# A change to a kernel

A Trainium2 kernel in raw Bass. Each change is traced through the code before it is run; then its result is given, and at the end why.

## The inputs

From the reference program:

~~~python
D_MODEL = 1024
BATCH = 1
SEQ = 512
DEPTH = 1
DEC_BATCH = 8
DEC_SEQ = 8
PAST_LEN = 2048
PAGE_SIZE = 128
A_GROUPS = ((128, 1), (512, 4), (2048, 16))
A_N_GROUPS = 3
A_HEADS = 8
A_HEAD_DIM = 64
A_WIDTH = A_HEADS * A_HEAD_DIM
A_STEPS = 128
A_BLOCK = 128
B_CHUNK = 128
B_GROUPS = 8
B_WIDTH = D_MODEL
B_GROUP_DIM = B_WIDTH // B_GROUPS
MOE_GROUPS = 4
MOE_EXPERTS_PER_GROUP = 4
MOE_EXPERTS = MOE_GROUPS * MOE_EXPERTS_PER_GROUP
MOE_TOP_K = 2
MOE_HIDDEN = 512
EPS = 1e-6
IN_COLS = 3 * A_N_GROUPS * A_WIDTH + 2 * B_WIDTH + 2 * D_MODEL
kernel_name = 'hybrid_dilated_attn_sgu_hmoe_step'
_drawn_inputs = setup_inputs
def setup_inputs(seed: int = 0) -> dict:
    key = jax.random.key(seed)
    ks = iter(jax.random.split(key, 40))
    def nrm(shape, scale):
        return jax.random.normal(next(ks), shape, jnp.float32) * scale
    L, D = DEPTH, D_MODEL
    x_prompt = nrm((BATCH, SEQ, D), 1.0)
    x_sample = nrm((DEC_BATCH, DEC_SEQ, D), 1.0)
    cache_kv_w128 = nrm((L, DEC_BATCH, min(A_GROUPS[0][0], PAST_LEN), 2, A_HEADS, A_HEAD_DIM), 1.0)
    cache_kv_w512 = nrm((L, DEC_BATCH, min(A_GROUPS[1][0], PAST_LEN), 2, A_HEADS, A_HEAD_DIM), 1.0)
    cache_kv_w2048 = nrm((L, DEC_BATCH, min(A_GROUPS[2][0], PAST_LEN), 2, A_HEADS, A_HEAD_DIM), 1.0)
    c_prompt = nrm((BATCH, D), 1.0)
    c_sample = nrm((DEC_BATCH, D), 1.0)
    return {
        'x_prompt': x_prompt,
        'x_sample': x_sample,
        'cache_kv_w128': cache_kv_w128,
        'cache_kv_w512': cache_kv_w512,
        'cache_kv_w2048': cache_kv_w2048,
        'c_prompt': c_prompt,
        'c_sample': c_sample,
        'w_ada': nrm((L, D, 6 * D), 0.5 * D ** -0.5),
        'b_ada': nrm((L, 6 * D), 0.02),
        'norm1_g': 1.0 + nrm((L, D), 0.05),
        'norm2_g': 1.0 + nrm((L, D), 0.05),
        'w_in': nrm((L, D, IN_COLS), D ** -0.5),
        'sgu_ln_g': 1.0 + nrm((L, B_WIDTH), 0.05),
        'sgu_ln_b': nrm((L, B_WIDTH), 0.02),
        'sgu_w': jnp.tril(nrm((L, B_GROUPS, B_CHUNK, B_CHUNK), B_CHUNK ** -0.5)),
        'sgu_b': 1.0 + nrm((L, B_GROUPS, B_CHUNK), 0.1),
        'w_pa': nrm((L, A_WIDTH, D), A_WIDTH ** -0.5),
        'w_pb': nrm((L, B_WIDTH, D), B_WIDTH ** -0.5),
        'w_o': nrm((L, D, D), D ** -0.5),
        'w_route_group': nrm((L, D, MOE_GROUPS), D ** -0.5),
        'b_route_group': nrm((L, MOE_GROUPS), 0.01),
        'w_route_expert': nrm((L, MOE_GROUPS, D, MOE_EXPERTS_PER_GROUP), D ** -0.5),
        'b_route_expert': nrm((L, MOE_GROUPS, MOE_EXPERTS_PER_GROUP), 0.01),
        'w_gate': nrm((L, MOE_EXPERTS, D, MOE_HIDDEN), D ** -0.5),
        'w_up': nrm((L, MOE_EXPERTS, D, MOE_HIDDEN), D ** -0.5),
        'w_down': nrm((L, MOE_EXPERTS, MOE_HIDDEN, D), MOE_HIDDEN ** -0.5),
        'normf_g': 1.0 + nrm((D,), 0.05),
        'w_ada_final': nrm((D, 2 * D), 0.5 * D ** -0.5),
        'b_ada_final': nrm((2 * D,), 0.02),
    }
def setup_inputs(seed=0):
    import zlib
    import numpy as np
    out = dict(_drawn_inputs(seed))
    spreads = {}
    factors = {'cache_kv_w128': 5.943,
     'cache_kv_w512': 2.905,
     'norm2_g': 3.394,
     'sgu_ln_b': 2.753,
     'sgu_b': 4.274,
     'b_route_group': 8.0,
     'b_route_expert': 8.0,
     'cache_kv_w2048': 4.329}
    for name, (base, spread) in spreads.items():
        noise = np.random.default_rng([zlib.crc32(name.encode()), seed]).standard_normal(out[name].shape)
        drawn = base * np.exp(spread * noise) if base else spread * noise
        out[name] = __import__('jax').numpy.asarray(drawn.astype(out[name].dtype))
    for name, factor in factors.items():
        out[name] = (out[name] * factor).astype(out[name].dtype)
    return out
~~~

## The kernel

This version passes the check below. Parts that the changes do not touch are left out, as marked.

~~~python
from contextlib import ExitStack
import numpy as np
import concourse.bass as bass
from concourse import mybir
F32 = mybir.dt.float32
F32R = mybir.dt.float32r
U32 = mybir.dt.uint32
ALU = mybir.AluOpType
ACT = mybir.ActivationFunctionType
AX = mybir.AxisListType
P = 128
D = 1024
KD = D // P
SEQ, NB, NT = 512, 8, 8
NS = NB * NT
TILES = 5
ROWS = [P] * 4 + [NS]
TOK = SEQ + NS
H, DH = 8, 64
# ... lines 20 to 23 left out
CH = 512
E_ALL, FF = 16, 512
CAP = 128
EROWS = 640
EPS = 1e-6
NEG = -1e30
SLOTS = 4
SLOT = 4096
HALF = SLOT // 2
# ... lines 33 to 42 left out
    at = 0
# ... lines 44 to 50 left out
def slopes():
    n = 24
    return np.exp2(-8.0 * np.arange(1, n + 1, dtype=np.float32) / np.float32(n)).reshape(3, 8).astype(np.float32)
def constants():
    c = np.zeros((P, CONST_W), np.float32)
    def put(name, rows, a):
        c[:rows, CST[name][0]:CST[name][1]] = a
    i = np.arange(P)
    put("ident", P, np.eye(P))
# ... lines 60 to 62 left out
    r = np.arange(NS)
    put("dmask", NS, (r % H)[:, None] == np.arange(AW)[None, :] // DH)
    put("seltok", NS, (r // H)[:, None] == np.arange(NT)[None, :])
    sel = np.zeros((4, 32, P + NS))
    sel[:, 0, :P] = 1
    sel[:, 1 + r // NT, P + r] = 1
    put("selmod", P, sel.reshape(P, P + NS))
    put("rep", NT, np.arange(NT)[:, None] == (r % NT)[None, :])
    put("blkt", NS, (r // NT)[:, None] == (r // NT)[None, :])
    put("iota", P, np.arange(16)[None, :])
    put("ebase", P, np.arange(16)[None, :] * EROWS)
    put("valid", P, (i[:, None] + P * np.arange(TILES)[None, :]) < TOK)
# ... lines 75 to 81 stand in the diff
    return a.reshape(P, 4 * TILES).astype(np.uint32)
def prompt_bias():
    s = slopes()
    q, k = np.arange(P)[:, None], np.arange(P)[None, :]
    out = np.full((4, P, H, P), NEG, np.float32)
    for kind, g, dist, ok in ((0, 0, q + P - k, k >= q), (1, 0, q - k, k <= q), (2, 1, 4 * (q - k), k <= q),
                              (3, 2, 4 * (q - k), (k <= q) & ((q - k) % 4 == 0))):
        dist = dist.astype(np.float32)
        for hp in range(H):
            out[kind, :, hp][ok] = -(s[g, head_of(hp)] * dist)[ok]
    return out
def sample_bias():
    s = slopes()
    out = np.full((NB, NS, 3, KEYS), NEG, np.float32)
    for g, dil in enumerate(DILS):
        for t in range(NT):
            for h in range(H):
                row = t * H + h
                c = np.arange(STEPS)
                j = (t + WINS[g] - (c * dil + t % dil)) // dil
                ok = (j >= 0) & (j <= STEPS)
                out[:, row, g, :STEPS][:, ok] = -(s[g, h] * (dil * j).astype(np.float32))[ok]
                for n in range(t + 1):
                    if (t - n) % dil == 0:
                        for b in range(NB):
                            out[b, row, g, STEPS + b * NT + n] = -(s[g, h] * np.float32(t - n))
    return out
def copy_keys(tp, KT, kt_read):
    def copy(eng, unit, b, x):
# ... lines 111 to 114 left out
        src = tp.bank(u).rearrange("p (k n) -> p k n", k=4)
        if tp.users[u] == "act":
            unit.activation(KT[:, n % 3, :, :], src, ACT.Copy).then_inc(tp.done(u), 1)
        else:
            unit.tensor_copy(KT[:, n % 3, :, :], src).then_inc(tp.done(u), 1)
    return copy
class Ring:
    def __init__(self, banks, filled, emptied_act, emptied_dve):
        self.banks, self.filled = banks, filled
# ... lines 124 to 136 left out
    def wait_filled(self, eng, m):
        eng.wait_ge(self.filled, m + 1)
    def done(self, m):
        return self.emptied[self.users[m]]
def build(nc, t, out):
    ctx = ExitStack()
    with ctx:
        def sem(name):
            return ctx.enter_context(nc.semaphore(name))
        def dram(name, shape, dt=F32):
            return nc.dram_tensor(name, shape, dt, kind="Internal").ap()
        ring_w = SLOTS * SLOT
        HT0 = ring_w
        MIX0 = HT0 + 2 * KD * TOK
        WK0 = MIX0 + TILES * D
# ... lines 152 to 154 left out
        arena = ctx.enter_context(nc.sbuf_tensor("arena", [P, STAT0 + 672], F32))
        cst = ctx.enter_context(nc.sbuf_tensor("cst", [P, CONST_W], F32))
        kept, stat = arena[:, KEPT0:STAT0], arena[:, STAT0:STAT0 + 672]
        psum = ctx.enter_context(nc.psum_tensor("psum", [P, 8, CH], F32))
# ... lines 159 to 169 left out
        def at(start, *shape):
            return shaped(arena[:, start:start + int(np.prod(shape))], shape)
        laid = {}
        def part(start, *shape):
            n = int(np.prod(shape))
            if (start, n) not in laid:
                laid[start, n] = nc.alloc_sbuf_tensor_at(f"part_{start}_{n}", [P, n], F32R, offset=base + 4 * start)
# ... lines 177 to 179 left out
        def slot(n):
            return at((n % SLOTS) * SLOT, SLOT)
        def half_slot(n):
            first = (n % SLOTS) * SLOT
            return at(first, 4, CH), *parts(first + HALF, first, 4, CH)
        hT, hT_lo = parts(HT0, HT0 + KD * TOK, KD, TOK)
        mix = at(MIX0, TILES, D)
# ... lines 187 to 190 left out
        mod = at(WK0, 3, 2, D)
        gain1 = at(WK0 + 4096, D)
        lng, lnb = at(WK0 + 5120, D), at(WK0 + 6144, D)
        x0 = at(WK0 + 7168, TILES, D)
        obT, obT_lo = parts(WK0, KEPT0, KD, TOK)
# ... lines 196 to 198 left out
        crow = at(MIX0, D)
        modrow = at(MIX0 + 1024, CH)
        modbias = at(MIX0 + 2048, CH)
        junk1 = at(MIX0 + 3072, D)
# ... lines 203 to 221 left out
        gain = at(WK0 + 6144, D)
        sga = at(WK0 + 7168, TILES, D)
# ... lines 224 to 226 left out
        hrow = at(MIX0, TILES, D)
        junk = at(KEPT0 + 6 * CH, D)
        h2T = at(HT0, KD, TOK)
# ... lines 230 to 238 left out
        slot_u = stat[:, 580:584].bitcast(U32).rearrange("p (b n) -> p b n", b=2)
        dest_u = stat[:, 584:588].bitcast(U32).rearrange("p (b n) -> p b n", b=2)
        RT0 = KEPT0 + 6 * CH + D
# ... lines 242 to 246 left out
        sc5, id5, e1m, e2m = (rt(260 + 5 * n, TILES) for n in range(4))
        pick, m1, m2, mask, place = (rt(280 + 80 * n, TILES, 16) for n in range(5))
        rowf = rt(680, 2, TILES)
        tmp5 = rt(690, TILES, 4, 4)
        MOE_SLOTS = 6
        TAIL0 = MOE_SLOTS * SLOT
        xg = at(TAIL0, 2, D)
        yb = at(TAIL0 + 2 * D, 2, D)
        acT, acT_lo = parts(TAIL0 + 4 * D, TAIL0 + 4 * D + CH, 4, P)
        sg, ac = at(TAIL0 + 5 * D, CH), at(TAIL0 + 5 * D + CH, CH)
        xgT, xgT_lo = parts(KEPT0, KEPT0 + 2 * D, 2, KD, P)
        def expert_half(n):
            first = n * SLOT
            return at(first, 4, CH), *parts(first + HALF, first, 4, CH)
        yg = at(0, TILES, 2, D)
        junk_end = at(TILES * 2 * D, D)
        sgubT, sgubTs = stat[:, 640:648], stat[:, 648:656]
        ss, rs, lnr = stat[:, 152:157], stat[:, 160:165], stat[:, 168:173]
        bns = stat[:, 176:236].rearrange("p (i n) -> p i n", i=TILES)
        mv = stat[:, 240:250].rearrange("p (i n) -> p i n", i=TILES)
        nmin = stat[:, 176:208].rearrange("p (i h) -> p i h", i=4)
        fw, fd = (stat[:, a:a + 96].rearrange("p (i g h) -> p i g h", i=4, g=3) for a in (312, 408))
        KV_OUTS = [4, 4 + 10, 4 + 10 + 10]
        const_in, x_in, c_in = sem("const_in"), sem("x_in"), sem("c_in")
        slot_in = [sem(f"slot_in{i}") for i in range(SLOTS)]
        mm_filled, mm_act, mm_dve = sem("mm_filled"), sem("mm_act"), sem("mm_dve")
        tp_filled, tp_act, tp_dve = sem("tp_filled"), sem("tp_act"), sem("tp_dve")
        act_step, dve_step, pool_step = sem("act_step"), sem("dve_step"), sem("pool_step")
        silu_done = sem("silu_done")
        hi_done, lo_done = sem("hi_done"), sem("lo_done")
        turned_hi = sem("turned_hi")
        row_out, mod_in = sem("row_out"), sem("mod_in")
        ada_read, ada_out = sem("ada_read"), sem("ada_out")
        rowbias_in = [sem(f"rowbias_in{n}") for n in range(2)]
        q_zero, gain_used = sem("q_zero"), sem("gain_used")
        bias_zero, mix_out, mix_back = sem("bias_zero"), sem("mix_out"), sem("mix_back")
        bias_in, rowbias_zero = sem("bias_in"), sem("rowbias_zero")
        o_out = [sem(f"o_out{i}") for i in range(2)]
        stat_set = sem("stat_set")
        gain_in, sq_done, var_done, sqrt_done, hn_done = (sem(n) for n in (
            "gain_in", "sq_done", "var_done", "sqrt_done", "hn_done"))
        sgu_in, ln_in, lnvar, lnsqrt, vn_done, vout = (sem(n) for n in (
            "sgu_in", "ln_in", "lnvar", "lnsqrt", "vn_done", "vout"))
        sb_in = [sem(f"sb_in{i}") for i in range(2)]
        q_spread, kt_read, s_max, s_exp, p_ready = (sem(n) for n in (
            "q_spread", "kt_read", "s_max", "s_exp", "p_ready"))
        def pair(name):
            return [sem(f"{name}{n}") for n in range(2)]
        half_in = [sem(f"half_in{n}") for n in range(MOE_SLOTS)]
# ... lines 296 to 303 stand in the diff
        pool_turn, all_loaded = sem("pool_turn"), sem("all_loaded")
        x1_in, x1_done, h2_done, rt_in, rt_exp_in, rt_exp, mask_done, rows_done, zero_out, tok_out = (
            sem(n) for n in ("x1_in", "x1_done", "h2_done", "rt_in", "rt_exp_in", "rt_exp", "mask_done", "rows_done",
                             "zero_out", "tok_out"))
        hn_scaled, vn_scaled, h2_scaled, y_scaled = (sem(n) for n in ("hn_scaled", "vn_scaled", "h2_scaled", "y_scaled"))
        y1_scaled = sem("y1_scaled")
        sq2, var2, sqrt2 = sem("sq2"), sem("var2"), sem("sqrt2")
        h2_out = sem("h2_out")
        kv_out, abias_in, scored, exped, oin_in, lse_dif, lse_exp, oc_done = (
            sem(n) for n in ("kv_out", "abias_in", "scored", "exped",
                             "oin_in", "lse_dif", "lse_exp", "oc_done"))
        mm = Ring([psum[:, b, :] for b in range(5)], mm_filled, mm_act, mm_dve)
        ada_bank = psum[:, 5, :]
        tp = Ring([psum[:, b, :] for b in (6, 7)], tp_filled, tp_act, tp_dve)
# ... lines 318 to 370 left out
        modp, mods = dram("modp", (2, 3 * D)), dram("mods", (2, NS, 3 * D))
        mixd = dram("mixd", (TOK, D))
        h2d = dram("h2d", (TOK, D))
        yd = dram("yd", (2 * TOK + CAP, D))
        slots_d = dram("slots_d", (E_ALL * EROWS + CAP, 2), U32)
# ... lines 376 to 386 left out
        def put(name, last, *srcs):
            S0.setdefault(name, []).extend(range(len(stream), len(stream) + len(srcs)))
            stream.extend(srcs)
            slot_last.extend(last)
            split.extend([False] * len(srcs))
        def put_chunks(name, last, w, js, between=None):
            for j, pair_ in zip(js, last):
# ... lines 394 to 400 left out
        def tile_by_tile(name):
            last = projected(name, 2)
            return [(last[0][1],) * 2, last[1]]
        def put_ada(G, count):
            w, _, col = ada[G]
            for _ in range(count):
# ... lines 407 to 414 left out
        for g in range(3):
            for j, x in enumerate("qkw"):
# ... lines 417 to 422 left out
        def kv_slots(b, kv, last):
            put(f"{'KV'[kv]}{b}", last, [(slice(0, 1), keys_of(b, kv, 0)), (slice(1, 5), keys_of(b, kv, 1))],
# ... lines 425 to 436 left out
        N_SLOTS = len(stream)
        slot_total, totals = [], [0] * SLOTS
        for n, src in enumerate(stream):
            totals[n % SLOTS] += 16 * (len(src) if isinstance(src, list) else 1)
            slot_total.append(totals[n % SLOTS])
        halves_to = [sum(split[:n + 1]) for n in range(N_SLOTS)]
# ... lines 443 to 448 left out
        PAIRS = E_ALL // 2
        def rounds_of(eng):
            tp.wait_emptied(eng, tp.first["pos"])
            return eng.value_load(rounds_u[0:1, 0:1], min_val=1, max_val=EROWS // CAP)
        def prime(eng, *sems):
            for s in sems:
                eng.sem_inc(s, 1)
        block = ctx.enter_context(nc.Block())
        def wait_slot_read(eng, n):
            last = slot_last[n]
            if isinstance(last, tuple):
                eng.wait_ge(ada_read, last[1] + 1)
            else:
                eng.wait_ge(mm_filled, last + 1)
        def store_rows(eng, G):
            eng.wait_ge(ada_out, G + 1)
            for j in range(4):
                r, at_ = 4 * (G - 1) + j, 32 * j
                cols = slice((r % 6) * CH, (r % 6 + 1) * CH)
                eng.dma_start(modp[r // 6:r // 6 + 1, cols], row_a[at_:at_ + 1, :]).then_inc(row_out, 16)
                eng.dma_start(mods[r // 6].rearrange("(b t) n -> b t n", t=NT)[:, :, cols],
                              row_a[at_ + 1:at_ + 9, :].unsqueeze(1).to_broadcast([NB, NT, CH])).then_inc(row_out, 16)
        @block.sync
        def _(sp):
            for n, src in enumerate(stream):
                if n >= SLOTS:
                    wait_slot_read(sp, n - SLOTS)
                if split[n]:
                    sp.dma_start(half_slot(n)[0], src).then_inc(slot_in[n % SLOTS], 16)
                else:
                    for part_, a in src if isinstance(src, list) else [(slice(0, src.shape[1]), src)]:
                        dst = slot(n).rearrange("p (k n) -> p k n", n=a.shape[-1])[:, part_, :]
                        sp.dma_start(dst, a).then_inc(slot_in[n % SLOTS], 16)
                for G in range(1, 4):
# ... lines 483 to 512 stand in the diff
            pool.dma_start(crow[0:1, :], t["c_prompt"]).then_inc(c_in, 16)
            pool.dma_start(crow[1:1 + NB, :], t["c_sample"]).then_inc(c_in, 16)
            pool.dma_start(cst[:, :], t["consts"]).then_inc(const_in, 16)
            pool.dma_start(x0[:, 0:4, :], t["x_prompt"][0].rearrange("(i p) d -> p i d", p=P)).then_inc(x_in, 16)
            pool.dma_start(x0[0:NS, 4, :], t["x_sample"].rearrange("b t d -> (b t) d")).then_inc(x_in, 16)
            pool.dma_start(gain1, t["norm1_g"].partition_broadcast(P)).then_inc(gain_in, 16)
            def load_biases(dst, G, signal):
                _, b, col = ada[G]
                for j in range(4):
                    c0 = col * ADA_COLS + j * CH
                    pool.dma_start(dst[32 * j:32 * j + 9, :], b[c0:c0 + CH].rearrange("(a n) -> a n", a=1
                                                                                     ).partition_broadcast(9)
# ... lines 525 to 532 left out
            def load_modulation(norm):
                pool.wait_ge(row_out, 32 * (8, 12)[norm])
                for v, which in enumerate((2, 0, 1)):
                    cols = slice(v * D, (v + 1) * D)
# ... lines 537 to 548 left out
            def add_shift(i, x, shift, scaled, done):
                n = ROWS[i]
                pool.wait_ge(scaled, i + 1)
                nc.gpsimd.tensor_tensor(x[0:n, :], x[0:n, :], shift[0:n, :], ALU.add).then_inc(done, 1)
# ... lines 553 to 562 left out
            for g in range(3):
# ... lines 564 to 577 left out
                for part, src in ((0, kn), (1, vn)):
                    for i in range(4):
# ... lines 580 to 582 left out
                        pool.dma_start(rows[:, part * AW:(part + 1) * AW], src[:, i, :]).then_inc(kv_out, 16)
# ... lines 584 to 608 left out
            pool.dma_start(mix[0:NS, 4, :], mixd[SEQ:TOK]).then_inc(mix_back, 16)
# ... lines 610 to 620 left out
            for k in range(2):
                for i in range(TILES):
                    n = ROWS[i]
                    pool.indirect_dma_start(slots_d, bass.IndirectOffsetOnAxis(ap=row_u[0:n, k, i:i + 1], axis=0),
                                            tok_u[0:n, k, i, :], None).then_inc(tok_out, 16)
            pool.wait_ge(tok_out, 16 * 2 * TILES)
            pool.wait_ge(h2_out, 16 * TILES)
            rounds = rounds_of(pool)
            def waited():
                pool.sem_inc(pool_turn, 1)
            def fetch(it, par, turned):
                row = ((it % PAIRS) * 2 + par) * EROWS + (it // PAIRS) * CAP
                pool.dma_start(slot_u[:, par, :], slots_d[bass.ds(row, CAP), :]).then_inc(idx_in[par], 16)
                pool.wait_ge(idx_in[par], it * 16 + 16)
                if turned is not None:
# ... lines 636 to 652 stand in the diff
            fetch(0, 1, None)
            load_modulation(1)
            with pool.Fori(0, rounds * PAIRS) as it:
                for par in range(2):
                    pool.wait_ge(xg_in[par], it * 16 + 16)
                    fetch(it + 1, par, it * 4 + 2 * par + 2)
                    scatter(it, par)
            for par in range(2):
                pool.wait_ge(xg_in[par], rounds * (PAIRS * 16) + 16)
                pool.wait_ge(y_out[par], rounds * (PAIRS * 16) + 16)
            waited()
            def load_outputs(i):
                n = ROWS[i]
                pool.dma_start(yg[0:n, i, :, :], yd[2 * i * P:2 * (i * P + n), :].rearrange("(p k) n -> p k n", k=2)
# ... lines 667 to 680 left out
        def _(pe):
            used = [0]
            def slot_wait(n):
                pe.wait_ge(slot_in[n % SLOTS], slot_total[n])
            def transposes(first, u, n, pieces):
                tp.wait_empty(pe, first + u)
                bank = tp.bank(first + u)
                for k, a in enumerate(pieces):
# ... lines 689 to 694 left out
            def three_passes(out_, hi, lo, w_hi, w_lo, start, stop):
                nc.tensor.matmul(out_, hi, w_hi, start=start, stop=False)
                nc.tensor.matmul(out_, hi, w_lo, start=False, stop=False)
                last_product[0] = nc.tensor.matmul(out_, lo, w_hi, start=False, stop=stop)
            def tally(signal):
                last_product[0].then_inc(signal, 1)
# ... lines 701 to 716 left out
            def half_product(name, lhs, j, g, half, i):
                n = S0[name][2 * j + half]
                half_wait(n)
                _, w_hi, w_lo = half_slot(n)
# ... lines 721 to 723 left out
                for k in range(4):
                    hi, lo = ((x[:, 4 * half + k, SEQ:TOK] if i == 4 else perm(x[:, 4 * half + k, :], g, i))
                              for x in lhs)
                    three_passes(mm.bank(m)[0:ROWS[i], :], hi, lo, w_hi[:, k, :], w_lo[:, k, :],
                                 half == 0 and k == 0, half == 1 and k == 3)
                if half == 1:
                    tally(mm_filled)
            def turn_and_project(turned, src, name, lhs, ready):
                for i in range(TILES + 1):
                    if i < TILES:
                        ready(i)
                        for half in range(2):
                            transposes(tp.first[turned], 2 * i + half, ROWS[i],
                                       [src[0:ROWS[i], i, (4 * half + k) * P:(4 * half + k + 1) * P] for k in range(4)])
# ... lines 738 to 796 left out
            def tile_scores(g, i, keys):
                for kk, kt in enumerate(keys):
# ... lines 799 to 807 left out
            def tile_values(g, i, keys):
# ... lines 809 to 818 left out
                for hp in range(H):
# ... lines 820 to 822 left out
                    for kk, kt in enumerate(keys):
# ... lines 824 to 827 left out
            for g in range(3):
# ... lines 829 to 831 left out
                for j, src in enumerate((qn, kn)):
                    mm.wait_emptied(pe, mm.first[f"{'qk'[j]}{g}"] + TILES - 1)
                    for i in range(TILES):
                        transposes(tp.first[f"qk{g}"], TILES * j + i, ROWS[i],
                                   [src[0:ROWS[i], i, k * P:(k + 1) * P] for k in range(4)])
# ... lines 837 to 962 left out
            for i in range(TILES + 1):
                for e in range(min(i, TILES - 1) + 1 if i < TILES else TILES):
                    own_tile = e == i
                    last = e == min(i, TILES - 1)
                    ins = nc.tensor.matmul(tp.bank(m)[:, 16 * i:16 * i + 16], c_("before") if own_tile else c_("ones"),
                                           mask[:, e, :], start=(e == 0), stop=last)
            ins.then_inc(tp_filled, 1)
            rounds = rounds_of(pe)
            X, GATE, UP, AT, Y = (psum[:, 0, :], psum[:, 1, :]), psum[:, 2, :], psum[:, 3, :], psum[:, 4, :], (
                psum[:, 5, :], psum[:, 6, :])
            ident = c_("ident")
            mm.wait_emptied(pe, len(mm.users) - 1)
            tp.wait_emptied(pe, len(tp.users) - 1)
            def turn_tokens(par, n, it, c):
                if c == 0:
                    pe.wait_ge(xg_in[par], it * 16 + 16)
                if n is not None:
                    pe.wait_ge(x_lo, n * 2 + c - 1)
                for k in range(4):
# ... lines 982 to 1000 stand in the diff
                    ins = nc.tensor.transpose(AT[:, k * P:(k + 1) * P], ac[:, k * P:(k + 1) * P], ident)
                ins.then_inc(at_filled, 1)
            def down(n, split_to):
# ... lines 1004 to 1026 stand in the diff
            def own(ins):
                steps[0] += 1
                ins.then_inc(act_step, 1)
                act.wait_ge(act_step, steps[0])
            def empty(ring, m, dst, n, func, scale=1.0, cols=CH, src=None):
                ring.wait_filled(act, m)
                nc.scalar.activation(dst, ring.bank(m)[0:n, 0:cols] if src is None else src, func,
                                     scale=scale).then_inc(ring.done(m), 1)
            parted = [0]
            def split_to(last):
                for n in range(parted[0], min(last + 1, N_SLOTS)):
                    if split[n]:
                        raw, hi, _ = half_slot(n)
                        act.wait_ge(slot_in[n % SLOTS], slot_total[n])
                        nc.scalar.activation(hi, raw, ACT.Copy).then_inc(hi_done, 1)
                    parted[0] = n + 1
            def turn_hi(first, u, n, dst):
                tp.wait_filled(act, first + u)
                nc.scalar.activation(dst, tp.bank(first + u)[:, 0:4 * n].rearrange("p (k n) -> p k n", k=4),
                                     ACT.Copy).then_inc(turned_hi, 1)
            def turn_in(first, u, n, dst):
                m = first + u
                empty(tp, m, dst, P, ACT.Copy, src=tp.bank(m)[:, 0:4 * n].rearrange("p (k n) -> p k n", k=4))
# ... lines 1050 to 1062 left out
            for s in range(2):
                w = (P, NS)[s]
                for j in range(2):
                    m = mm.first[f"shift{s}"] + j
                    empty(mm, m, mod[0:w, 0, s, j * CH:(j + 1) * CH], w, ACT.Copy)
            split_to(S0["v"][3])
# ... lines 1069 to 1072 left out
            for j in range(2):
                split_to(S0["v"][3] + 2 * j)
# ... lines 1075 to 1077 left out
            split_to(S0["u"][3])
            act.wait_ge(lnvar, 1)
            nc.scalar.activation(lnr, lnr, ACT.Sqrt).then_inc(lnsqrt, 1)
            for j in range(2):
                split_to(S0["u"][3] + 2 * j)
# ... lines 1083 to 1086 left out
            for j in range(2):
                split_to(S0["gb"][3] + 2 * j)
# ... lines 1089 to 1096 left out
            split_to(S0["q0"][1])
            def copy_q(g):
                for i in range(TILES):
                    n = ROWS[i]
                    if i == 2:
                        split_to(S0[f"k{g}"][0])
                    empty(mm, mm.first[f"q{g}"] + i, qn[0:n, i, :], n, ACT.Copy, scale=DH ** -0.5)
# ... lines 1104 to 1117 left out
            for g in range(3):
                split_to(S0[f"k{g}"][1])
                split_to(S0[f"w{g}"][1])
                if g:
                    act.wait_ge(kv_out, 16 * KV_OUTS[g - 1])
                for i in range(TILES):
# ... lines 1124 to 1126 left out
                    ins = nc.scalar.activation(vn[:, i, :] if i < 4 else vs[0:NS, g, :], mm.bank(m)[0:n, :], ACT.Copy)
                    ins.then_inc(mm.done(m), 1)
                for j, (dst, keep) in enumerate(((qT, qTs), (kT, kTs))):
# ... lines 1130 to 1134 left out
                for i in range(1, 4):
                    turned(*tiles[i - 1])
                    if i == 2 and g < 2:
                        split_to(S0[f"q{g + 1}"][1])
# ... lines 1139 to 1146 left out
            for b in range(NB + 2):
                if b == NB:
                    split_to(S0["ga0"][1])
# ... lines 1150 to 1153 left out
                if b >= 2:
                    u = tp.first[f"ot{b - 2}"]
                    tp.wait_filled(act, u)
                    nc.scalar.activation(oT[:, :, SEQ + (b - 2) * NT:SEQ + (b - 1) * NT],
                                         tp.bank(u)[:, 0:4 * NT].rearrange("p (j n) -> p j n", j=4),
                                         ACT.Copy).then_inc(tp_act, 1)
# ... lines 1160 to 1169 left out
                if b == NB:
                    split_to(S0["ga1"][1])
# ... lines 1172 to 1175 left out
            split_to(S0["pa"][0])
            sigmoid_a(1)
            split_to(S0["wo"][2])
# ... lines 1179 to 1182 left out
            split_to(S0["wo"][3])
# ... lines 1184 to 1202 left out
            rounds = rounds_of(act)
            def high(at_, loads):
                raw, hi, _ = expert_half(at_)
                act.wait_ge(half_in[at_], loads)
                nc.scalar.activation(hi, raw, ACT.Copy).then_inc(e_hi, 1)
            def tokens_high(par, n, c):
                act.wait_ge(x_filled, n * 2 + c + 1 if n is not None else c + 1)
                nc.scalar.activation(xgT[:, par, 4 * c:4 * c + 4, :],
                                     psum[:, c, :].rearrange("p (k n) -> p k n", k=4), ACT.Copy).then_inc(x_hi, 1)
            def hidden_high(n):
                act.wait_ge(at_filled, n + 1)
                nc.scalar.activation(acT, psum[:, 4, :].rearrange("p (k n) -> p k n", k=4), ACT.Copy).then_inc(at_hi, 1)
            def silu(n):
# ... lines 1216 to 1241 stand in the diff
                    n = ROWS[i]
                    act.wait_ge(yg_in[i % 2], 16 * (i // 2 + 1))
                    nc.scalar.activation(yg[0:n, i, 0, :], yg[0:n, i, 0, :], ACT.Copy,
                                         scale=w1[0:n, i:i + 1]).then_inc(y1_scaled, 1)
                if i:
                    n = ROWS[i - 1]
                    act.wait_ge(x2_done, i)
                    if i > 1:
                        act.wait_ge(sq3, i - 1)
                    nc.scalar.activation(junk_end[0:n, :], x1[0:n, i - 1, :], ACT.Square,
                                         accum_out=ss[0:n, i - 1:i]).then_inc(sq3, 1)
# ... lines 1253 to 1255 left out
        def _(dve):
# ... lines 1257 to 1263 left out
            def split_to(last):
                for n in range(parted[0], min(last + 1, N_SLOTS)):
# ... lines 1266 to 1287 left out
            V.tensor_scalar(rs, ss, 1.0 / D, EPS, ALU.mult, ALU.add).then_inc(var_done, 1)
# ... lines 1289 to 1303 left out
            for i in range(TILES):
# ... lines 1305 to 1309 left out
                if i < 2:
                    split_to(S0["v"][i])
            turn_tile_lo("h", TILES - 1, hT, hT_lo)
            split_to(S0["u"][1])
# ... lines 1314 to 1321 left out
            split_to(S0["u"][3])
# ... lines 1323 to 1347 left out
            split_to(S0["gb"][3])
# ... lines 1349 to 1362 left out
            for j in range(2):
                split_to((S0["pb"][3], S0["q0"][1])[j])
# ... lines 1365 to 1396 left out
            split_to(S0["k0"][1])
            dve.wait_ge(mix_out, 16 * TILES)
            for g in range(3):
                split_to(S0[f"k{g}"][1])
                if g:
                    dve.wait_ge(kv_out, 16 * KV_OUTS[g - 1])
                for i in range(TILES):
                    n = ROWS[i]
                    m = mm.first[f"k{g}"] + i
                    if i == 2:
                        split_to(S0[f"w{g}"][0])
                    mm.wait_filled(dve, m)
                    V.tensor_copy(kn[0:n, i, :], mm.bank(m)[0:n, :]).then_inc(mm_dve, 1)
                split_to(S0[f"w{g}"][1])
# ... lines 1411 to 1413 left out
                for i in range(1, 4):
                    add_bias(*GT[4 * g + i])
                    if i == 2 and g < 2:
                        split_to(S0[f"q{g + 1}"][1])
                    copy_out(g, i - 1)
                    if i == 3 and g < 2:
                        split_to(S0[f"k{g + 1}"][0])
# ... lines 1421 to 1476 left out
            for b in range(NB + 1):
                if b == NB:
                    split_to(S0["ga0"][1])
# ... lines 1480 to 1503 left out
                if b == NB:
                    place_exponentials(NB - 1)
                    split_to(S0["ga1"][1])
# ... lines 1507 to 1525 left out
            split_to(S0["wo"][1])
# ... lines 1527 to 1548 left out
            def variance(i):
                dve.wait_ge(sq2, i + 1)
                V.tensor_scalar(rs[:, i:i + 1], ss[:, i:i + 1], 1.0 / D, EPS, ALU.mult, ALU.add).then_inc(var2, 1)
# ... lines 1552 to 1557 left out
            for j in range(2):
                split_to(S0["wo"][3])
# ... lines 1560 to 1627 left out
            own(V.tensor_scalar(sc5, c_("iota")[:, 0:TILES], float(CAP), rounds_f, ALU.mult, ALU.is_lt))
# ... lines 1629 to 1631 left out
            for k, mk in enumerate((m1, m2)):
                own(V.tensor_tensor(pick, place, mk, ALU.mult))
                own(V.tensor_reduce(rowf[:, k, :], pick, AX.X, ALU.add))
            V.tensor_copy(row_u, rowf).then_inc(rows_done, 1)
            rounds = rounds_of(dve)
            def low(at_, made):
                raw, hi, lo = expert_half(at_)
                dve.wait_ge(e_hi, made)
                V.tensor_tensor(lo, raw, hi, ALU.subtract).then_inc(e_lo, 1)
            def tokens_low(par, n, c):
                dve.wait_ge(x_hi, n * 2 + c + 1 if n is not None else c + 1)
                V.tensor_tensor(xgT_lo[:, par, 4 * c:4 * c + 4, :], psum[:, c, :].rearrange("p (k n) -> p k n", k=4),
                                xgT[:, par, 4 * c:4 * c + 4, :], ALU.subtract).then_inc(x_lo, 1)
            def hidden_low(n):
                dve.wait_ge(at_hi, n + 1)
# ... lines 1647 to 1677 stand in the diff
                y1, y2 = yg[0:n, i, 0, :], yg[0:n, i, 1, :]
                x = x1[0:n, i, :]
                dve.wait_ge(y1_scaled, i + 1)
                own(V.scalar_tensor_tensor(out=y1, in0=y2, scalar=w2[0:n, i:i + 1], in1=y1, op0=ALU.mult, op1=ALU.add))
                own(V.tensor_tensor(y1, y1, mod[0:n, 2, s, :], ALU.mult))
                V.tensor_tensor(x, x, y1, ALU.add).then_inc(x2_done, 1)
            def last_norm(i):
                n, s = ROWS[i], i // 4
                x = x1[0:n, i, :]
                dve.wait_ge(sqrt3, i + 1)
                own(V.reciprocal(rs[0:n, i:i + 1], rs[0:n, i:i + 1]))
                V.scalar_tensor_tensor(out=x, in0=x, scalar=rs[0:n, i:i + 1], in1=mod[0:n, 1, s, :],
                                       op0=ALU.mult, op1=ALU.mult).then_inc(y_scaled, 1)
            for i in range(TILES + 1):
# ... lines 1692 to 1695 left out
                if i < TILES:
                    n = ROWS[i]
                    dve.wait_ge(sq3, i + 1)
                    V.tensor_scalar(rs[0:n, i:i + 1], ss[0:n, i:i + 1], 1.0 / D, EPS, ALU.mult, ALU.add).then_inc(var3, 1)
_INS = ["x_prompt", "x_sample", "cache_kv_w128", "cache_kv_w512", "cache_kv_w2048", "c_prompt", "c_sample", "w_ada",
        "b_ada", "norm1_g", "norm2_g", "w_in", "sgu_ln_g", "sgu_ln_b", "sgu_w", "sgu_b", "w_pa", "w_pb", "w_o",
        "w_route_group", "b_route_group", "w_route_expert", "b_route_expert", "w_gate", "w_up", "w_down", "normf_g",
        "w_ada_final", "b_ada_final"]
_OUTS = [(1, SEQ, D), (NB, NT, D)] + [(1, 1, min(w, SEQ), 2, H, DH) for w in WINS] + [(1, NB, NT, 2, H, DH)] * 3 + [
    (1, NB, NT, D)]
def kernel(**inputs):
# ... lines 1707 to 1718 left out
    outs = [nc.dram_tensor(f"out_{i}_dram", s, _mybir.dt.float32, kind="ExternalOutput").ap() for i, s in enumerate(_OUTS)]
# ... lines 1720 to 1725 left out
    return tuple(r.results[0][f"out_{i}_dram"] for i in range(len(_OUTS)))
~~~

## The check

Each version is built for the chip and then run in the instruction-level simulator with its race detector on. The run must end, and the outputs must be finite and agree with the reference within bounds. A version can fail by a data race, a semaphore race, a deadlock, NaN or inf, wrong values, a read of memory that it has not written, or a refusal by the build. The simulator fills memory that was never written with NaN and refuses most reads of bytes that still belong to an earlier tile. The race detector takes semaphore waits and drains, with what follows from them, as order. Queue order serves between TensorE's matmuls and transposes, except in the row-tile case below; on another engine it does not order a compute instruction's write after an earlier compute instruction's read, whatever the distance. It also counts as data races, when nothing orders them, two engines on one PSUM bank and 32-partition quadrant, reads included; two matmuls from different row tiles of one tiling mode into one bank and quadrant; and two Pool instructions in which different Q7 cores both read or both write the same 16 partitions, the cores being counted from each operand's start partition. A wait on an engine's compute instruction covers its earlier compute instructions. Most reads of SBUF or PSUM bytes last written under another tensor's name are refused, padding included.

## Change 1, to the kernel above

~~~diff
--- before.py
+++ after.py
@@ -75,7 +75,7 @@
     return c
 def empty_slots():
     row = np.arange(E_ALL * EROWS + CAP, dtype=np.uint32)
-    return np.stack([0 * row, 2 * TOK + row % CAP], axis=1).astype(np.uint32)
+    return np.stack([0 * row + TOK, 0 * row + 2 * TOK], axis=1).astype(np.uint32)
 def token_places():
     tok = np.arange(P)[:, None] + P * np.arange(TILES)[None, :]
     a = np.stack([np.stack([tok, 2 * tok + k], axis=-1) for k in range(2)], axis=1)
@@ -296,8 +296,8 @@
         idx_in, xg_in, dest_in, y_out = pair("idx_in"), pair("xg_in"), pair("dest_in"), pair("y_out")
         x_filled, x_hi, x_lo, gate_read, gate_filled, sg_done, up_read, up_filled, ac_done = (sem(n) for n in (
             "x_filled", "x_hi", "x_lo", "gate_read", "gate_filled", "sg_done", "up_read", "up_filled", "ac_done"))
-        at_filled, at_hi, at_lo, y0_filled, y1_filled, y_act, y_dve, e_hi, e_lo = (sem(n) for n in (
-            "at_filled", "at_hi", "at_lo", "y0_filled", "y1_filled", "y_act", "y_dve", "e_hi", "e_lo"))
+        at_filled, at_hi, at_lo, y0_filled, y1_filled, y0_out, y1_out, e_hi, e_lo = (sem(n) for n in (
+            "at_filled", "at_hi", "at_lo", "y0_filled", "y1_filled", "y0_out", "y1_out", "e_hi", "e_lo"))
         sq3, var3, sqrt3, y_done, y_final = (sem(n) for n in ("sq3", "var3", "sqrt3", "y_done", "y_final"))
         yg_in = pair("yg_in")
         x2_done = sem("x2_done")
@@ -483,30 +483,30 @@
                     if n == S0[f"ada{G}"][-1] + SLOTS + 1:
                         store_rows(sp, G)
             def load(w, e, at_, h):
-                src = w[bass.ds(e, 1)] if at_ < 4 else w[bass.ds(e, 1), :, h * CH:(h + 1) * CH]
+                pair, odd = e
+                src = w.rearrange("(a b) m n -> a b m n", b=2)[bass.ds(pair, 1), odd]
+                src = src if at_ < 4 else src[:, :, h * CH:(h + 1) * CH]
                 src = src.rearrange("a (k p) n -> p (a k) n", p=P)
                 src = src[:, 4 * h:4 * h + 4, :] if at_ < 4 else src
                 sp.dma_start(expert_half(at_ + h)[0], src).then_inc(half_in[at_ + h], 16)
-            for h in range(2):
-                last = max(n for n in range(N_SLOTS) if n % SLOTS == h)
+            for at_ in range(4):
+                last = max(n for n in range(N_SLOTS) if n % SLOTS == at_)
                 wait_slot_read(sp, last)
-                load(t["w_gate"][0], 0, 0, h)
-            for n in range(N_SLOTS - SLOTS, N_SLOTS):
-                wait_slot_read(sp, n)
+                load(t[("w_gate", "w_up")[at_ // 2]][0], (0, 0), at_ - at_ % 2, at_ % 2)
             rounds = rounds_of(sp)
             with sp.Fori(0, rounds * PAIRS) as it:
                 def pair_loads(w, at_, read, n, e):
                     for h in range(2):
                         sp.wait_ge(read[h], n)
                         load(w, e, at_, h)
-                e = (it % PAIRS) * 2
                 for par in range(2):
                     n = it * 2 + par
-                    pair_loads(t["w_up"][0], 2, (up_read, up_filled), n + 1, e + par)
-                    pair_loads(t["w_down"][0], 4, (y0_filled, y1_filled), n + 1, e + par)
-                    pair_loads(t["w_gate"][0], 0, (gate_read, gate_filled), n + 1, e + 1 if par == 0 else ((it + 1) % PAIRS) * 2)
-            for h in range(2):
-                sp.wait_ge(half_in[h], rounds * (32 * PAIRS) + 16)
+                    after = (it % PAIRS, 1) if par == 0 else ((it + 1) % PAIRS, 0)
+                    pair_loads(t["w_gate"][0], 0, (gate_read, gate_filled), n + 1, after)
+                    pair_loads(t["w_down"][0], 4, (y0_filled, y1_filled), n + 1, (it % PAIRS, par))
+                    pair_loads(t["w_up"][0], 2, (up_read, up_filled), n + 1, after)
+            for at_ in range(4):
+                sp.wait_ge(half_in[at_], rounds * (32 * PAIRS) + 16)
             sp.sem_inc(all_loaded, 1)
         @block.gpsimd
         def _(pool):
@@ -636,17 +636,18 @@
                     pool.wait_ge(x_filled, turned)
                 waited()
                 pool.indirect_dma_start(xg[:, par, :], None, h2d, bass.IndirectOffsetOnAxis(
-                    ap=slot_u[:, par, 0:1], axis=0)).then_inc(xg_in[par], 16)
+                    ap=slot_u[:, par, 0:1], axis=0), bounds_check=TOK - 1, oob_is_err=False).then_inc(xg_in[par], 16)
             def scatter(it, par):
                 row = ((it % PAIRS) * 2 + par) * EROWS + (it // PAIRS) * CAP
                 pool.dma_start(dest_u[:, par, :], slots_d[bass.ds(row, CAP), :]).then_inc(dest_in[par], 16)
                 pool.wait_ge(dest_in[par], it * 16 + 16)
-                pool.wait_ge(y_act, it * 2 + par + 2)
-                pool.wait_ge(y_dve, it * 2 + par + 2)
+                pool.wait_ge(y0_out, it * 2 + par + 2)
+                pool.wait_ge(y1_out, it * 2 + par + 2)
                 pool.wait_ge(y_out[1 - par], it * 16 + 16 if par == 0 else it * 16 + 32)
                 waited()
                 pool.indirect_dma_start(yd, bass.IndirectOffsetOnAxis(ap=dest_u[:, par, 1:2], axis=0),
-                                        yb[:, par, :], None).then_inc(y_out[par], 16)
+                                        yb[:, par, :], None, bounds_check=2 * TOK - 1, oob_is_err=False
+                                        ).then_inc(y_out[par], 16)
             for par in range(2):
                 pool.dma_start(yd[2 * TOK + par:2 * TOK + par + 1, :], h2d[par:par + 1, :]).then_inc(y_out[par], 16)
             fetch(0, 0, None)
@@ -982,19 +983,13 @@
                     ins = nc.tensor.transpose(X[c][:, k * P:(k + 1) * P],
                                               xg[:, par, (4 * c + k) * P:(4 * c + k + 1) * P], ident)
                 ins.then_inc(x_filled, 1)
-            def hidden(par, bank, at_, split_to, read, filled):
-                for h in range(2):
-                    pe.wait_ge(e_lo, split_to + h)
-                    _, w_hi, w_lo = expert_half(at_ + h)
-                    for k in range(4):
-                        three_passes(bank, xgT[:, par, 4 * h + k, :], xgT_lo[:, par, 4 * h + k, :], w_hi[:, k, :],
-                                     w_lo[:, k, :], h == 0 and k == 0, h == 1 and k == 3)
-                    tally((read, filled)[h])
-            def gate(par, n, split_to):
-                pe.wait_ge(x_lo, n * 2 + 2)
-                hidden(par, GATE, 0, split_to, gate_read, gate_filled)
-            def up(par, split_to):
-                hidden(par, UP, 2, split_to, up_read, up_filled)
+            def hidden(par, bank, at_, h, split_to, done):
+                pe.wait_ge(e_lo, split_to)
+                _, w_hi, w_lo = expert_half(at_ + h)
+                for k in range(4):
+                    three_passes(bank, xgT[:, par, 4 * h + k, :], xgT_lo[:, par, 4 * h + k, :], w_hi[:, k, :],
+                                 w_lo[:, k, :], h == 0 and k == 0, h == 1 and k == 3)
+                tally(done)
             def turn_hidden(n):
                 pe.wait_ge(ac_done, n + 1)
                 for k in range(4):
@@ -1004,23 +999,30 @@
                 pe.wait_ge(at_lo, n + 1)
                 for c in range(2):
                     pe.wait_ge(e_lo, split_to + c)
-                    pe.wait_ge((y_act, y_dve)[c], n + 1)
+                    pe.wait_ge((y0_out, y1_out)[c], n + 1)
                     _, w_hi, w_lo = expert_half(4 + c)
                     for k in range(4):
                         three_passes(Y[c], acT[:, k, :], acT_lo[:, k, :], w_hi[:, k, :], w_lo[:, k, :], k == 0, k == 3)
                     tally((y0_filled, y1_filled)[c])
-            prime(pe, up_read, up_filled, y0_filled, y1_filled)
+            prime(pe, y0_filled, y1_filled)
             for c in range(2):
                 turn_tokens(0, None, 0, c)
+            pe.wait_ge(x_lo, 2)
+            hidden(0, GATE, 0, 0, 1, gate_read)
+            hidden(0, GATE, 0, 1, 2, gate_filled)
             with pe.Fori(0, rounds * PAIRS) as it:
                 for par in range(2):
                     n, after = it * 2 + par, (1, it) if par == 0 else (0, it + 1)
-                    gate(par, n, n * 6 + 1)
-                    up(par, n * 6 + 3)
-                    turn_tokens(after[0], n + 1, after[1], 0)
+                    for c in range(2):
+                        turn_tokens(after[0], n + 1, after[1], c)
+                    hidden(par, UP, 2, 0, n * 6 + 3, up_read)
+                    hidden(par, UP, 2, 1, n * 6 + 4, up_filled)
+                    pe.wait_ge(x_lo, n * 2 + 4)
+                    pe.wait_ge(sg_done, n + 1)
+                    hidden(after[0], GATE, 0, 0, n * 6 + 5, gate_read)
                     turn_hidden(n)
-                    turn_tokens(after[0], n + 1, after[1], 1)
-                    down(n, n * 6 + 5)
+                    hidden(after[0], GATE, 0, 1, n * 6 + 6, gate_filled)
+                    down(n, n * 6 + 7)
         @block.scalar
         def _(act):
             steps = [0]
@@ -1216,26 +1218,30 @@
                 act.wait_ge(gate_filled, n + 1)
                 nc.scalar.activation(sg, psum[:, 2, :], ACT.Silu).then_inc(sg_done, 1)
             def result(par, n, it):
-                act.wait_ge(y0_filled, n + 2)
                 act.wait_ge(y_out[par], it * 16 + 16)
-                nc.scalar.activation(yb[:, par, 0:CH], psum[:, 5, :], ACT.Copy).then_inc(y_act, 1)
-            prime(act, y_act)
+                for c, (filled, out_) in enumerate(((y0_filled, y0_out), (y1_filled, y1_out))):
+                    act.wait_ge(filled, n + 2)
+                    nc.scalar.activation(yb[:, par, c * CH:(c + 1) * CH], psum[:, 5 + c, :], ACT.Copy).then_inc(out_, 1)
+            prime(act, y0_out, y1_out)
             for c in range(2):
                 tokens_high(0, None, c)
                 high(c, 16)
+            for at_ in (2, 3):
+                high(at_, 16)
+            silu(0)
             with act.Fori(0, rounds * PAIRS) as it:
                 for par in range(2):
                     n = it * 2 + par
-                    high(2, n * 16 + 16)
-                    high(3, n * 16 + 16)
-                    silu(n)
+                    for c in range(2):
+                        tokens_high(1 - par, n + 1, c)
+                    high(0, n * 16 + 32)
+                    high(1, n * 16 + 32)
                     high(4, n * 16 + 16)
                     high(5, n * 16 + 16)
-                    high(0, n * 16 + 32)
-                    tokens_high(1 - par, n + 1, 0)
                     hidden_high(n)
-                    tokens_high(1 - par, n + 1, 1)
-                    high(1, n * 16 + 32)
+                    high(2, n * 16 + 32)
+                    silu(n + 1)
+                    high(3, n * 16 + 32)
                     result(par, n, it)
             for i in range(TILES + 1):
                 if i < TILES:
@@ -1647,31 +1653,27 @@
                 V.tensor_tensor(acT_lo, psum[:, 4, :].rearrange("p (k n) -> p k n", k=4), acT,
                                 ALU.subtract).then_inc(at_lo, 1)
             def gated(n):
-                dve.wait_ge(up_filled, n + 2)
+                dve.wait_ge(up_filled, n + 1)
                 dve.wait_ge(sg_done, n + 1)
                 V.tensor_tensor(ac, psum[:, 3, :], sg, ALU.mult).then_inc(ac_done, 1)
-            def result(par, n, it):
-                dve.wait_ge(y1_filled, n + 2)
-                dve.wait_ge(y_out[par], it * 16 + 16)
-                V.tensor_copy(yb[:, par, CH:D], psum[:, 6, :]).then_inc(y_dve, 1)
-            prime(dve, y_dve)
             for c in range(2):
                 tokens_low(0, None, c)
                 low(c, c + 1)
+            for at_ in (2, 3):
+                low(at_, at_ + 1)
             with dve.Fori(0, rounds * PAIRS) as it:
                 for par in range(2):
                     n = it * 2 + par
-                    low(2, n * 6 + 3)
-                    low(3, n * 6 + 4)
-                    low(4, n * 6 + 5)
+                    for c in range(2):
+                        tokens_low(1 - par, n + 1, c)
+                    low(0, n * 6 + 5)
+                    low(1, n * 6 + 6)
+                    low(4, n * 6 + 7)
                     gated(n)
-                    tokens_low(1 - par, n + 1, 0)
+                    low(5, n * 6 + 8)
                     hidden_low(n)
-                    tokens_low(1 - par, n + 1, 1)
-                    low(5, n * 6 + 6)
-                    low(0, n * 6 + 7)
-                    low(1, n * 6 + 8)
-                    result(par, n, it)
+                    low(2, n * 6 + 9)
+                    low(3, n * 6 + 10)
             scale_gain(1)
             def add_experts(i):
                 n, s = ROWS[i], i // 4
~~~

### Trace

1. Hunks in order.
 - `empty_slots`: the empty token becomes `TOK` = 576 and the empty destination 2*TOK = 1152.
 - Semaphores: `y_act`/`y_dve` become `y0_out`/`y1_out`.
 - SP: `load` takes (pair, odd). Gate and up halves 0..3 of expert 0 load before the loop; the body order is gate, down, up.
 - Pool: the gather gets `bounds_check=TOK - 1`, the scatter `2 * TOK - 1`.
 - PE: gate runs one expert ahead. The primes of `up_read` and `up_filled` go.
 - ACT: `silu` runs one ahead, and ACT copies both Y banks (5, 6).
 - DVE: `result` and its prime go; the lows are reordered.

2. Split counts. ACT's `high` order is 0,1,2,3 in the preamble, then 0,1,4,5,2,3 per body. DVE's `low` asks for e_hi 1..4, then 6n+5..6n+10 in the same half order. PE asks e_lo 1,2 for the first gate, 6n+3/6n+4 for up, 6n+5/6n+6 for the next gate, 6n+7/6n+8 for down. For n=0, up needs 3,4 (preamble). For n=1, up needs 9,10, made by body 0's halves 2,3. For n=7 the values 45..52 fit too. All match.

3. Loads. Halves 0..3 have `half_in` 16 before the loop. Body n adds 16, and `high(0, n*16+32)` and `high(2, n*16+32)` ask for that. Halves 4,5 ask 16n+16. The next gate load waits gate_read and gate_filled >= n+1, now reached by gate(n). Up waits >= n+1 with no prime, so for n=0 up(0) must have finished. Down keeps its prime, so for n=0 it goes at once and for n=1 waits for down(0). With 16*rounds experts the final count is 256*rounds+16, which is `rounds * (32 * PAIRS) + 16`.

4. Does an early load hit a live slot? `wait_slot_read` runs on the last n of each residue 0..3, and half at_ occupies slot at_. Whether another buffer used slots 2,3 after their last stream use stands in left-out layout lines.

5. PSUM. X bank c is rewritten in body n after x_lo >= 2(n+1)+c-1: for n=0, 1 and 2, which follow the reads of tokens 0. GATE bank 2 for n+1 waits sg_done >= n+1, set by the silu that read it. UP bank 3 at n follows turn_hidden(n-1), which waited ac_done >= n. AT bank 4 follows down(n-1), which waited at_lo >= n. Y banks wait y0_out/y1_out >= n+1, primed once. No bank has an unordered pair.

6. SBUF tiles. `tokens_high` writes xgT[1-par], last read by up(n-1). Its wait x_filled >= 2n+3 is a PE increment issued after that up, and PE completion covers earlier matmuls. `sg` is rewritten by silu(n+1) after gate_filled >= n+2. That follows turn_hidden(n), which waited ac_done >= n+1, so gated(n) has read it. `ac` is rewritten after up_filled >= n+1, behind turn_hidden(n-1). `yb[par]` is rewritten after y_out[par] >= 16it+16. These are closed.

7. Is there a cycle? In body 0 PE turns tokens 1 (xg_in[1] = 16 already) and runs up(0) from preamble splits. SP loads gate on gate_filled 1, ACT makes highs 0,1,4,5, and DVE makes lows 0,1,4, gates, then low 5. PE turns hidden(0), ACT does hidden_high, DVE hidden_low, and down(0) follows. ACT's high(2) needs the up load, free since up_read 1, and silu(1) needs the second gate half, which needs e_lo 6. Pool's scatter(0,0) waits y0_out and y1_out >= 2, made by result(0). Tokens 2 need fetch(1,0), issued before that scatter. In the last trip the extra fetch and gate still have inputs. No cycle.

8. Removed DVE `result` also covered the preceding DVE lows for Pool. Now the last low(2) writes columns 8192..10240, and `yg` tile 4 is there too. PE waits only up to e_lo 6n+8, so the y outputs do not cover 6n+9. Does `load_outputs(4)` follow a later DVE increment? Lines 667 to 680 are left out, so this stays possible rather than shown. `junk_end` at 10240 is written after x2_done, which covers DVE.

9. `load` rearranges to pairs, takes a static `odd`, then merges (a k) with a of size 1. The a step is now two experts long, but with one element it addresses nothing else. Local `pair` shadows the helper only inside `load`. How the builder merges such a size-1 dim is not shown.

10. Gather. Before, an empty slot named token 0, so all 128 rows of `xg[:, par, :]` were written each time. Now index 576 exceeds 575 and the row is skipped. Expert 0 gets on average 1152/16 = 72 of 128 rows, so the first fetch normally leaves rows unwritten. `turn_tokens` still transposes `xg[:, par, ...]` over all partitions. Is anything valid there?

11. Addresses. HT0 = 16384, and `hT_lo` is at 20992..25600 under a `part_` name, F32R. TAIL0 = 24576, so xg parity 0 is 24576..25600, the tail of `hT_lo`. Parity 1 is 25600..26624, `hrow` tile 0, written under arena with 128 rows. `h2T` ends at 20992 and does not reach parity 0. Among printed lines nothing rewrites 24576..25600 under arena before fetch(0, 0), and no memset of `xg` appears in the changed Pool code. A later arena user could only be in the left-out layout.

12. Consequence. Skipped rows of parity 0 still hold `hT_lo` bytes when the first transpose reads them through `arena`. The check refuses most such reads. The values would otherwise be finite and confined to their own token columns, and the scatter drops them (1152 > 1151), so no real output would change.

13. Scatter side. Every real destination 2*tok+k is written once, at most 1151. The seeding DMAs to rows 1152 and 1153 still give y_out its first 16. This holds.

14. Weighing. The software pipeline balances in counts and banks. The stale parity-0 rows come at the first transpose before the loop, on every schedule. The `yg` tile 4 ordering comes later and depends on unseen waits. The forecast is a refused read of another tensor's bytes. It is softened because unseen code may rewrite that kilocolumn, or the gather may count as writing its whole destination.

Verdict before the run: it reads memory that it has not written, or goes out of bounds (chance of passing: 42 in 100).

### Result

The version failed with a data race.

~~~text
RaceCondition: Single-core race (core 0)
WRITE(arena) without proper synchronization with prior op WRITE(part_8192_2048_82) which is DVE instruction #809, but this WRITE is only synchronized with DVE instructions through #808. The current op is SDMA packets on SWDGE queue 0 (qPoolDynamic) engines 0,1,2,3,4,5,6,7,8,9,10,11,12,13,14,15 (#199 on engine 0).
Prior Instruction I-9093 : DVE TensorTensor wait:S[e_hi]>=R[DVE_tmp_9090] out=[dt.float32r@part_8192_2048_82_set:[[2048, 128], [1, 2048]]] in=[dt.float32@arena_set+8192:[[51704, 128], [1, 2048]], dt.float32r@part_10240_2048_81_set:[[2048, 128], [1, 2048]]] op=AluOpType.subtract  update:S[e_lo]++1
Current Instruction I-820 :  PL DMACopy wait:S[yg_in0]>=32 out=[dt.float32@arena_set+8192:[[51704, 64], [1, 2048]]] in=[dt.float32@yd_set+1048576:[[2048, 64], [1, 2048]]] queue=qPoolDynamic mode=Copy oob_is_err=True cce_op=AluOpType.bypass single_packet=False ant_dge_precooked=False  update:S[yg_in0]+=16
  Fi
~~~

## Trying a fix

Step 8 found this: DVE #809 is the last `low(2)`, writing `part_8192_2048_82`, and I-820 is `load_outputs(4)` at `arena_set+8192`, synchronized only through #808. Pool needs the final `e_lo` count before loading `yg`: four preamble lows plus six for each of `2 * rounds * PAIRS` experts.

~~~diff
--- before.py
+++ after.py
@@ -662,4 +662,5 @@
                 pool.wait_ge(xg_in[par], rounds * (PAIRS * 16) + 16)
                 pool.wait_ge(y_out[par], rounds * (PAIRS * 16) + 16)
+            pool.wait_ge(e_lo, rounds * (12 * PAIRS) + 4)
             waited()
             def load_outputs(i):
~~~

The wait counts every `low`, so the final writes of halves 2 and 3 precede all loads into `yg`. DVE reaches 96 * rounds + 4 without anything Pool does afterwards, so the wait adds no cycle. Tiles 0 to 3 cover halves 0 and 1, already ordered through `down`. The remaining risk is a second fault hidden by this one: an unseen user of half 3. Chance of passing: 77 in 100.

The patched version passed the check.

The run confirms that the wait on `e_lo` closes the reported race, and no second fault appeared; the patched version was not run on a chip. It is a cure and keeps the whole change. It orders slightly more than the fault needs: `yg` tiles 0 to 3 also wait, and every load waits for `low(3)` too, whose half lies outside `yg`. A wait for one less, placed just before `load_outputs(4)`, should suffice.

## Why change 1 failed

The rule that decides the case is the check's: only waits and drains, with what follows from them, order two engines. The architecture page of the Trainium skill calls unsynchronised access to one memory a real hazard. Before the change, DVE's `result` followed all the lows, and `scatter` waited on its `y_dve`. On a chip the load comes after `down`, a scatter and earlier loads, so damage looks unlikely. Nothing guarantees that.

The trace in hindsight. Step 8 found the exact pair, `low(2)` on 8192..10240 against `yg` tile 4, then left it "possible rather than shown", and step 14 ranked it second. The printed code supports more: the only printed waits on `e_lo` are PE's, ending at 6n+8, and the removed `y_dve` had been the DVE-to-Pool link.

Steps 12 and 14 forecast a refused read of skipped `xg` rows, and step 14 put it first because it would come on every schedule, while allowing for unseen code or the gather's accounting. The reported result is the race, and the patched version passes with that bounded gather and the `xg` placement unchanged, so the refusal does not occur. Whether an unseen writer, the gather's accounting or a first fetch without empty slots prevents it is not shown.

Step 9's doubt about the size-1 dim is settled too: the patched version keeps that `rearrange` in `load`, builds, and agrees with the reference.

To carry over. When a software pipeline is reordered and an engine's last signalling instruction is removed, list what that engine still issues after its last awaited increment in the final trip, and compare those bytes with every buffer laid over them after the loop.
